# A change to a kernel

A Trainium2 kernel in raw Bass. Each change is traced through the code before it is run; then its result is given, and at the end why.

## The inputs

From the reference program:

~~~python
D_MODEL = 1024
BATCH = 1
SEQ = 256
DEPTH = 2
GRID_W = 64
CTX_LEN = 256
EPS = 1e-6
ROPE_BASE = 10000.0
QBLOCK = 128
N_MOD = 6
MLA_HEADS = 4
MLA_Q_RANK = 256
MLA_KV_RANK = 128
MLA_NOPE = 64
MLA_ROPE = 32
MLA_V = 64
MLA_SCALE = (MLA_NOPE + MLA_ROPE) ** -0.5
SWA_HEADS = 4
SWA_KV_HEADS = 2
SWA_HEAD_DIM = 64
SWA_WINDOW = 128
SWA_SCALE = SWA_HEAD_DIM ** -0.5
DIFF_HEADS = 4
DIFF_QK = 32
DIFF_V = 64
DIFF_SCALE = DIFF_QK ** -0.5
POOL_WINDOWS = (2, 4, 8, 16)
POOL_GROUP = 64
MIX_A = MLA_HEADS * MLA_V
MIX_B = SWA_HEADS * SWA_HEAD_DIM
MIX_C = DIFF_HEADS * DIFF_V
MIX_D = len(POOL_WINDOWS) * POOL_GROUP
D_MIX = MIX_A + MIX_B + MIX_C + MIX_D
IN_SIZES = (MLA_Q_RANK, MLA_KV_RANK, MLA_ROPE,
            SWA_HEADS * SWA_HEAD_DIM, SWA_KV_HEADS * SWA_HEAD_DIM, SWA_KV_HEADS * SWA_HEAD_DIM,
            2 * DIFF_HEADS * DIFF_QK, 2 * DIFF_HEADS * DIFF_QK, DIFF_HEADS * DIFF_V,
            MIX_D)
D_IN = sum(IN_SIZES)
N_EXPERT_GROUPS = 4
D_EXPERT = 512
def setup_inputs(seed: int = 0) -> dict:
    key = jax.random.key(seed)
    ks = jax.random.split(key, 24)
    f32 = jnp.float32
    def nrm(k, shape, scale):
        return jax.random.normal(k, shape, f32) * scale
    return {
        "x": nrm(ks[0], (BATCH, SEQ, D_MODEL), 1.0),
        "c": nrm(ks[1], (BATCH, D_MODEL), 1.0),
        "ctx": nrm(ks[2], (BATCH, CTX_LEN, D_MODEL), 1.0),
        "c_ctx": nrm(ks[3], (D_MODEL,), 1.0),
        "ada_w": nrm(ks[4], (DEPTH, D_MODEL, N_MOD * D_MODEL), 0.5 * D_MODEL ** -0.5),
        "ada_b": nrm(ks[5], (DEPTH, N_MOD * D_MODEL), 0.02),
        "norm_g": 1.0 + nrm(ks[6], (DEPTH, 4, D_MODEL), 0.05),
        "w_in": nrm(ks[7], (DEPTH, D_MODEL, D_IN), D_MODEL ** -0.5),
        "mla_q_gain": 1.0 + nrm(ks[8], (DEPTH, MLA_Q_RANK), 0.05),
        "mla_kv_gain": 1.0 + nrm(ks[9], (DEPTH, MLA_KV_RANK), 0.05),
        "mla_w_uq": nrm(ks[10], (DEPTH, MLA_Q_RANK, MLA_HEADS * (MLA_NOPE + MLA_ROPE)), MLA_Q_RANK ** -0.5),
        "mla_w_ukv": nrm(ks[11], (DEPTH, MLA_KV_RANK, MLA_HEADS * (MLA_NOPE + MLA_V)), MLA_KV_RANK ** -0.5),
        "swa_sink": nrm(ks[12], (DEPTH, SWA_HEADS), 0.5),
        "diff_lambda": nrm(ks[13], (DEPTH, 4, DIFF_QK), 0.1),
        "diff_subln": 1.0 + nrm(ks[14], (DEPTH, DIFF_V), 0.05),
        "pool_w": nrm(ks[15], (DEPTH, len(POOL_WINDOWS), POOL_GROUP, POOL_GROUP), POOL_GROUP ** -0.5),
        "pool_scale": 1.0 + nrm(ks[16], (DEPTH, MIX_D), 0.1),
        "w_out": nrm(ks[17], (DEPTH, D_MIX, D_MODEL), D_MIX ** -0.5),
        "router_gw": nrm(ks[18], (DEPTH, D_MODEL, N_EXPERT_GROUPS), D_MODEL ** -0.5),
        "router_gb": nrm(ks[19], (DEPTH, N_EXPERT_GROUPS), 0.01),
        "router_ew": nrm(ks[20], (DEPTH, D_MODEL, N_EXPERTS), D_MODEL ** -0.5),
        "router_eb": nrm(ks[21], (DEPTH, N_EXPERTS), 0.01),
        "exp_w_gu": nrm(ks[22], (DEPTH, N_EXPERTS, D_MODEL, 2 * D_EXPERT), D_MODEL ** -0.5),
        "exp_w_down": nrm(ks[23], (DEPTH, N_EXPERTS, D_EXPERT, D_MODEL), D_EXPERT ** -0.5),
    }
def setup_inputs(seed=0):
    import zlib
    import numpy as np
    out = dict(_drawn_inputs(seed))
    spreads = {}
    factors = {'mla_kv_gain': 8.0,
     'swa_sink': 64.0,
     'router_gb': 3.499,
     'diff_subln': 5.161,
     'router_eb': 5.585}
    for name, (base, spread) in spreads.items():
        noise = np.random.default_rng([zlib.crc32(name.encode()), seed]).standard_normal(out[name].shape)
        drawn = base * np.exp(spread * noise) if base else spread * noise
        out[name] = jnp.asarray(drawn.astype(out[name].dtype))
    for name, factor in factors.items():
        out[name] = (out[name] * factor).astype(out[name].dtype)
    return out
~~~

## The kernel

This version passes the check below. Parts that the changes do not touch are left out, as marked.

~~~python
import concourse.bass as bass
from concourse import mybir
from contextlib import ExitStack
import numpy as np
F32 = mybir.dt.float32
BF16 = mybir.dt.bfloat16
I32 = mybir.dt.int32
ALU = mybir.AluOpType
ACT = mybir.ActivationFunctionType
AX = mybir.AxisListType
ds = bass.ds
P = 128
D = 1024
KD = D // P
SEQ = 256
NTOK = 512
DEPTH = 2
GRID_W = 64
EPS = 1e-6
HEADS = 4
# ... lines 21 to 25 left out
DIFF_QK = 32
DIFF_SCALE = DIFF_QK ** -0.5
N_EXP, N_GRP, PER_GRP, F_EXP = 16, 4, 4, 512
BLK = 32
MORE = NTOK // BLK - 1
QUADS = P // BLK
MAXBLK = (2 * NTOK + N_EXP * (BLK - 1)) // BLK
COLS = MAXBLK + 3
LAM_INIT = [0.8 - 0.6 * float(np.exp(-0.3 * L)) for L in range(DEPTH)]
# ... lines 35 to 39 left out
CST = {}
# ... lines 41 to 46 left out
        CST[name] = (cols, cols + a.shape[1])
# ... lines 48 to 57 left out
        rows = SEQ // GRID_W
# ... lines 59 to 86 left out
    put("earlier", np.tile((np.arange(4)[None, :] < np.arange(4)[:, None]).reshape(1, 16), (P, 1)))
# ... lines 88 to 108 left out
    def mark(self, family, *keys, by=1):
        self.count[family] = self.count.get(family, 0) + by
        for key in keys:
            assert key not in self.where, key
            self.where[key] = (family, self.count[family])
        return self.sem(family), by
    def name(self, family, key):
        self.where[key] = (family, self.count[family])
    def at(self, *key):
        if self.known is None:
            return self.sem("unknown"), 1
        family, n = self.known.where[key]
        return self.sem(family), n
    def bank(self, *job):
        return (self.known or self).bank_of.get(job, 0)
def hybrid_block(nc, A, out, known=None):
    ctx = ExitStack()
    with ctx:
        M = Marks(nc, ctx, known)
        mark, at, sem = M.mark, M.at, M.sem
        def sb(name, shape, dt=F32):
            return ctx.enter_context(nc.sbuf_tensor(name, shape, dt))
# ... lines 131 to 137 left out
        W = [sb(f"weights{i}", [P, EXP_W]) for i in range(2)]
        stage = [W[i // 3][:, i % 3 * 4 * D:(i % 3 + 1) * 4 * D] for i in range(6)]
        x_tok = sb("x_tok", [P, 4, D])
        hT = sb("hT", [P, KD, NTOK])
        R1 = sb("R1", [P, 4 * D])
        rows = R1[:, :].rearrange("p (t d) -> p t d", t=4)
        mixT = hT
        spare_w = sb("spare_w", [P, 4 * D])
        def part(region, lo, n, s=None, **kw):
# ... lines 147 to 200 left out
        ckv = part(lat, 2 * NTOK, NTOK)
        kr = part(lat, 3 * NTOK, NTOK)
# ... lines 203 to 217 left out
        ada_sb = part(spare_w, o + 3 * NTOK, NTOK)
        cst = sb("cst", [P, CST["loaded"][1]])
# ... lines 220 to 227 left out
        vecT = sb("vecT", [P, 74])
        ada_bT = sb("ada_bT", [P, 96])
        c_sb = sb("c_sb", [P, 2, KD])
        c_t = sb("c_t", [P, 2, KD])
        silu_c = sb("silu_c", [P, KD, 32])
        mod = [sb(f"mod{L}", [P, 48, 2]) for L in range(DEPTH)]
        amp = [sb(f"amp{L}", [P, 4, KD, 2]) for L in range(DEPTH)]
        rt_b = sb("rt_b", [P, DEPTH, 20])
        neg_sink = sb("neg_sink", [P, DEPTH * 4])
        dl = sb("dl", [P, DEPTH, 4, DIFF_QK])
# ... lines 238 to 240 left out
        subln = sb("subln", [P, DEPTH, 64])
# ... lines 242 to 274 left out
        psum = ctx.enter_context(nc.psum_tensor("psum", [P, 8, 512], F32))
        RING, B_SUM, B_ADA = range(6), 6, 7
# ... lines 277 to 280 left out
        ident = C("ident")
# ... lines 282 to 297 left out
        def landed_lo(L, triple, place):
            if place:
                return (triple + (L * uses(place) + 1)) * 16
            first = isinstance(triple, int) and triple == 0
# ... lines 302 to 304 left out
        def turned_before(L, u):
            first = 2 * (len(units(L)) // 3)
# ... lines 307 to 317 left out
        TILES = {"cq0": (0, 0), "cq1": (P, 0), "ckv": (C_CKV, 1), "kr": (C_KR, 1), "bk": (C_BK - C_BQ, 1), "bq0": (0, 0),
                 "bq1": (0, 0), "dq0": (0, 0), "dq1": (P, 0), "dk0": (C_DK - C_DQ, 1), "dk1": (C_DK - C_DQ + P, 1),
                 "u0": (C_U - C_DV, 0), "u1": (C_U - C_DV + P, 0)}
        VALUES = {"bv": (P, range(4)), "dv0": (256, range(2)), "dv1": (256, range(2, 4))}
        ROPES = [{"kr": (kr[64:96, 0:SEQ], "diff", 64, 96), "qr": (qr[:, 0:SEQ], "diff", 0, P), "bk": (bks[L][:, 0:SEQ], "swa", 0, P)} for L in range(DEPTH)]
        for L in range(DEPTH):
            for j in range(2):
# ... lines 325 to 331 stand in the diff
        stage1 = [(("in", 1, 0), 3), (("ada", 1, 4), 1), (("in", 1, 1), 4), (("ada", 1, 5), 2), (("in", 1, 2), 5),
                  (("ada", 1, 6), 0), (("ada", 1, 7), 2), (("in", 1, 3), 3), (("ada", 1, 8), 0), (("ada", 1, 9), 4),
                  (("ada", 1, 10), 0), (("ada", 1, 11), 4), (("out", 1, 0), 3), (("out", 1, 1), 5)]
        items += [it for it, _ in stage1]
        item_no = {it: n for n, it in enumerate(items)}
        first_buffers = {("ada", 0, 0): 0, ("ada", 0, 1): 1, ("ada", 0, 2): 2, ("ada", 0, 3): 5, ("ada", 0, 4): 0,
                         ("ada", 0, 5): 0, ("ada", 0, 6): 0, ("in", 0, 0): 3, ("in", 0, 1): 5, ("in", 0, 2): 4, ("in", 0, 3): 3}
        buffers, n = [], 0
        for it in items[:n_stage0]:
            if it in first_buffers:
                buffers.append(first_buffers[it])
            else:
                buffers.append(4 - n % 2)
                n += 1
# ... lines 346 to 351 stand in the diff
            if kind == "in":
                a, b = IN_CHUNKS[i]
                return A["w_in"][L].rearrange("(k p) n -> p k n", p=P)[:, :, a:b]
            return A["w_out"][L].rearrange("(k p) n -> p k n", p=P)[:, :, i * 512:(i + 1) * 512]
        def staged(it):
            kind, L, i = it
            b = stage[buffers[item_no[it]]]
# ... lines 359 to 366 left out
        def _(pe):
            last_read = {}
            taken = {}
            def reuse(bank, key):
                if bank in last_read:
                    pe.wait_ge(*at(*last_read[bank]))
                last_read[bank] = key
                taken[bank] = len(M.where) + len(taken) / 10
            def take(*job, banks=RING):
                bank = min(banks, key=lambda x: taken.get(x, -1))
                reuse(bank, ("read",) + job)
                M.bank_of[job] = bank
                return psum[:, bank, :]
# ... lines 380 to 385 left out
            def ada_item(S, it):
                _, L, i = it
                pe.wait_ge(*at("staged", item_no[it]))
                r, kk = i // 4, i % 4
                if kk == 0:
                    reuse(B_ADA, ("ada_sb", L, r))
                w = staged(it)
                for k2 in range(2):
                    k = 2 * kk + k2
                    for g in range(4):
# ... lines 396 to 401 stand in the diff
                for g in range(4):
                    mm = nc.tensor.matmul(psum[32 * g:32 * g + 32, B_ADA, :], ones[:, 0:32], ada_acc[:, g * 512:(g + 1) * 512],
                                          start=True, stop=True, skip_group_check=True)
                mm.then_inc(*mark(S, ("ada_sum", L, r)))
            def ada_turn(S, L, r):
                pe.wait_ge(*at("ada_sb", L, r))
                t = take("adaT", L, r)
                for q in range(4):
                    mm = nc.tensor.transpose(t[:, q * P:(q + 1) * P], ada_sb[:, q * P:(q + 1) * P], ident)
# ... lines 411 to 419 stand in the diff
                        if name in ("bq0", "bq1"):
                            for b in range(2):
                                c0 = b * P + int(name[2]) * 64
                                mm = nc.tensor.matmul(t[64 * b:64 * b + 64, lo:hi], w[:, k, c0:c0 + 64], hT[:, k, lo:hi],
                                                      start=(k == 0), stop=(k == KD - 1), skip_group_check=True)
                        elif name == "kr":
                            for g in range(lo // P, hi // P):
                                mm = nc.tensor.matmul(t[MLA_ROPE * g:MLA_ROPE * (g + 1), 0:P], w[:, k, col:col + MLA_ROPE],
                                                      hT[:, k, g * P:(g + 1) * P], start=(k == 0), stop=(k == KD - 1), skip_group_check=True)
                        else:
                            mm = nc.tensor.matmul(t[:, lo:hi], w[:, k, col:col + P], hT[:, k, lo:hi],
                                                  start=(k == 0), stop=(k == KD - 1))
                    return mm
                for c, names in enumerate((("cq0", "cq1", "ckv", "kr"), ("bk", "bv", "bq0", "bq1"),
                                           ("dq0", "dk0", "dq1", "dk1"), ("dv0", "dv1", "u0", "u1"))):
# ... lines 435 to 440 stand in the diff
                        turn_combined("pe_comb1", L, 1)
                        t = {name: take(name, L) for name in ("ckv", "kr")}
                        for lo in (0, SEQ):
                            for name in ("ckv", "kr"):
                                mm = tile(name, w, t[name], lo, lo + SEQ)
                                if lo:
                                    used = [("used", item_no[it])] if name == "kr" else []
                                    mm.then_inc(*mark(S, ("filled", name, L), *used))
                        continue
                    for name in names:
# ... lines 451 to 460 left out
                        used = [("used", item_no[it])] if name == names[-1] else []
                        mm.then_inc(*mark(S, ("filled", name, L), *used))
# ... lines 463 to 598 left out
                        nc.tensor.transpose(t[0:64, 0:P], row_src[:, :], ident).then_inc(*mark(S, ("filled", "rowT", L)))
# ... lines 600 to 632 left out
            def out_some(L, tt, half, banks=range(8)):
                it = ("out", L, half)
# ... lines 635 to 641 left out
            def out_diff(L, tt):
                pe.wait_ge(*at("mixT", L, tt))
                for half in range(2):
                    it = ("out", L, half)
# ... lines 646 to 648 left out
                    used = [("used", item_no[it])] if tt == tiles(L) - 1 else []
# ... lines 650 to 688 left out
                nc.tensor.matmul(t[:, 0:n], C("before"), chosen[:, 0:n], start=True, stop=False)
# ... lines 690 to 725 left out
                nc.tensor.matmul(t[:, 0:n], C("before"), chosen[:, 0:n], start=True, stop=False)
# ... lines 727 to 870 left out
            def turn_combined(S, L, s):
                for tt in (2 * s, 2 * s + 1):
                    pe.wait_ge(*at("xs", L, tt))
                for kk in range(KD // 2):
                    t = take("yT", L, s, kk)
                    for i in range(2):
                        k = 2 * kk + i
                        for tt in range(2):
                            mm = nc.tensor.transpose(t[:, (2 * i + tt) * P:(2 * i + tt + 1) * P],
                                                     yb[2 * s + tt][:, k * P:(k + 1) * P], ident)
# ... lines 881 to 903 stand in the diff
                    pe.wait_ge(*at("banks_out", L - 1))
                    turn_combined("pe_comb", L, 0)
                project(L)
                latent_projections(L)
                mix(L)
                project_out(L)
                if L == 0:
# ... lines 911 to 915 left out
        def small_weights(eng, L, S):
            for j in range(2):
                src = A["mla_w_uq"][L].rearrange("(j p) (h c) -> p j h c", p=P, h=HEADS)[:, j, :, :]
                for at_col, lo, hi in ((0, 0, MLA_NOPE), (2 * P, MLA_NOPE, MLA_QK)):
                    dst = w_uq[:, j, at_col:at_col + HEADS * (hi - lo)].rearrange("p (h c) -> p h c", h=HEADS)
                    eng.dma_start(dst, src[:, :, lo:hi]).then_inc(*mark(S, by=16))
            eng.dma_start(w_ukv[:, :], A["mla_w_ukv"][L]).then_inc(*mark(S, by=16))
            eng.dma_start(w_rt[:, :, 0:4], A["router_gw"][L].rearrange("(k p) n -> p k n", p=P)).then_inc(*mark(S, by=16))
            eng.dma_start(w_rt[:, :, 4:20], A["router_ew"][L].rearrange("(k p) n -> p k n", p=P)).then_inc(*mark(S, by=16))
            if L:
                eng.memset(w_pool[:, :, :], 0.0)
                for j in range(2):
                    ins = eng.memset(up[j][:, :, :], 0.0)
                ins.then_inc(*mark("g_pads", ("pads", L)))
            eng.wait_ge(*at("pads", L))
            for g in range(4):
                lo = 64 * (g % 2)
                eng.dma_start(w_pool[lo:lo + 64, g // 2, lo:lo + 64], A["pool_w"][L, g])\
                    .then_inc(*mark(S, *([("small_w", L)] if g == 3 else []), by=16))
        def read(eng, *job):
            eng.wait_ge(*at("filled", *job))
            return psum[:, M.bank(*job), :]
        @block.scalar
        def _(act):
# ... lines 940 to 974 left out
            def modulate_combined(L, s):
                S = f"act_mod{L}{s}"
                act.wait_ge(*at("amp", L, 0))
                for kk in range(KD // 2):
                    src = read(act, "yT", L, s, kk)
                    for i in range(2):
                        k = 2 * kk + i
                        a(hT[:, k, s * SEQ:(s + 1) * SEQ], src[:, i * SEQ:(i + 1) * SEQ], ACT.Identity,
                          scale=amp[L][:, 0, k, s:s + 1], bias=mod[L][:, k, s:s + 1])\
# ... lines 984 to 999 left out
                    keys = [("read", "kr", L), ("tile", L, "kr")] if g == 3 else []
# ... lines 1001 to 1012 left out
                        .then_inc(*mark(S, ("read", f"bq{j}", L), ("tile", L, f"bq{j}")))
# ... lines 1014 to 1043 left out
                a(qr[:, 0:SEQ], src[:, 0:SEQ], ACT.Copy, scale=MLA_SCALE).then_inc(*mark(S, ("read", "qr", L), ("tile", L, "qr")))
# ... lines 1045 to 1058 left out
            def mix(L):
# ... lines 1060 to 1062 left out
                def softmax(u):
# ... lines 1064 to 1071 left out
                    for v in range(2 if kind == "diff" else 1):
                        if v == 1 and U[u - 1][0] == "diff":
                            act.wait_ge(*at("prob", L, u - 1))
                        a((prob[u % (AHEAD + 1)] if v == 0 else prob2)[:, 0:nk], read(act, "s", L, u, v)[:, 0:nk], ACT.Exp,
                          bias=s_[:, v:v + 1], accum_out=s_[:, 2 + v:3 + v])\
# ... lines 1077 to 1216 left out
            def combine_last():
                S, L = "act_comb1", 1
                for tt in range(2):
                    sums = psum[:, 4:8, tt * 256:(tt + 1) * 256]
                    ins = a(yb[tt].rearrange("p (j c) -> p j c", j=4), sums, ACT.Square, accum_out=rs[:, 20, tt:tt + 1])
                ins.then_inc(*mark(S, ("y_sq", L)))
                act.wait_ge(*at("y_sq", L))
                a(rs[:, 21, 0:2], rs[:, 20, 0:2], ACT.Ln, scale=1.0 / D, bias=C("eps")).then_inc(*mark(S, ("y_ln", L)))
                act.wait_ge(*at("y_ln", L))
                a(rs[:, 22, 0:2], rs[:, 21, 0:2], ACT.Exp, scale=-0.5).then_inc(*mark(S, ("y_rstd", L)))
            def combine(L):
                S, nt = f"act_comb{L}", tiles(L)
                def y_stats(tt):
# ... lines 1230 to 1232 left out
                    a(rs[:, 21, tt:tt + 1], rs[:, 20, tt:tt + 1], ACT.Ln, scale=1.0 / D, bias=C("eps")).then_inc(*mark(S, ("y_ln", L, tt)))
                    act.wait_ge(*at("y_ln", L, tt))
                    a(rs[:, 22, tt:tt + 1], rs[:, 21, tt:tt + 1], ACT.Exp, scale=-0.5).then_inc(*mark(S, ("y_rstd", L, tt)))
# ... lines 1236 to 1244 left out
            with nc.allow_non_contiguous_dma(reason="small vectors"):
                act.dma_start(c_sb[:, 0, :], A["c"].rearrange("o (p k) -> p (o k)", p=P)).then_inc(*mark("dma_c", by=16))
                act.dma_start(c_sb[:, 1, :], A["c_ctx"].rearrange("(p k) -> p k", p=P)).then_inc(*mark("dma_c", ("c",), by=16))
                lo, hi = CST["soon"]
                act.dma_start(cst[:, lo:hi], A["constants"][:, lo:hi]).then_inc(*mark("dma_soon", ("soon",), by=16))
                for i, (lo, src) in enumerate([
                        (0, A["norm_g"].rearrange("l i (k p) -> (l i k) p", p=P)),
                        (64, A["mla_q_gain"].rearrange("l (k p) -> (l k) p", p=P)),
                        (68, A["mla_kv_gain"]),
                        (70, A["pool_scale"].rearrange("l (k p) -> (l k) p", p=P))]):
# ... lines 1255 to 1289 stand in the diff
                    act.wait_ge(*at("lam_dots"))
                    a(dlp[:, :, :, 0:1].rearrange("p a b c -> p (a b c)"), dls[:, :], ACT.Exp).then_inc(*mark("act_lam", ("lam_exp",)))
                mix(L)
                project_out(L)
                route(L)
                act.preload_act_table(ACT.Silu)
                if L == 0:
                    experts(L)
# ... lines 1298 to 1303 left out
        def _(v):
            tt_, ts, stt = nc.vector.tensor_tensor, nc.vector.tensor_scalar, nc.vector.scalar_tensor_tensor
            red = nc.vector.tensor_reduce
            def ada_rows(S, L, r):
                if L and r:
                    v.wait_ge(*at("ada_sum", L, r))
                else:
                    v.wait_ge(*at("used", item_no[("ada", L, 4 * r + 3)]))
                if (L, r) != (0, 0):
                    v.wait_ge(*at("filled", "adaT", *((L, r - 1) if r else (L - 1, 2))))
                nc.vector.tensor_copy(ada_sb[:, :], psum[:, B_ADA, :]).then_inc(*mark(S, ("ada_sb", L, r)))
            def ada_fold(S, L, r):
                for k in range(KD):
                    it = ("ada", L, 4 * r + k // 2)
                    w, c = staged(it)[:, k % 2, :, :].rearrange("p g n -> p (g n)"), silu_c[:, k, 0:1]
                    used = [("used", item_no[it])] if k % 2 else []
                    if k % 2 == 0:
                        v.wait_ge(*at("staged", item_no[it]))
                    if k == 0:
                        ts(ada_acc, w, c, None, ALU.mult).then_inc(*mark(S, ("fold", L, r, k)))
                    else:
                        v.wait_ge(*at("fold", L, r, k - 1))
                        stt(ada_acc, w, c, ada_acc, ALU.mult, ALU.add)\
                            .then_inc(*mark(S, ("fold", L, r, k), *used, *([("folded", L, r)] if k == KD - 1 else [])))
            def ada_columns(S, L, r):
                t = read(v, "adaT", L, r).rearrange("p (q g c) -> p q g c", q=4, g=4)
                for q in range(4):
                    dst = mod[L][:, r * 16:(r + 1) * 16, :].rearrange("p (g q) s -> p q g s", q=4)[:, q, :, :]
                    b = ada_bT[:, L * 48 + r * 16:L * 48 + (r + 1) * 16].rearrange("p (g q) -> p q g", q=4)[:, q, :]
                    ins = tt_(dst, t[:, q, :, 0:2], b.unsqueeze(2).to_broadcast([P, 4, 2]), ALU.add)
                ins.then_inc(*mark(S, ("read", "adaT", L, r)))
                v.wait_ge(*at("read", "adaT", L, r))
                def gains(i):
                    return vecT[:, L * 32 + i * 8:L * 32 + i * 8 + 8].unsqueeze(2).to_broadcast([P, 8, 2])
                if r == 0:
                    stt(amp[L][:, 0, :, :], mod[L][:, 8:16, :], 1.0, gains(0), ALU.add, ALU.mult).then_inc(*mark(S, ("amp", L, 0)))
                elif r == 1:
                    tt_(amp[L][:, 1, :, :], mod[L][:, 16:24, :], gains(1), ALU.mult).then_inc(*mark(S, ("amp", L, 1)))
                else:
                    tt_(amp[L][:, 3, :, :], mod[L][:, 40:48, :], gains(3), ALU.mult)
                    stt(amp[L][:, 2, :, :], mod[L][:, 32:40, :], 1.0, gains(2), ALU.add, ALU.mult).then_inc(*mark(S, ("amp", L, 2)))
            roped = []
            def rope(S, L, name):
# ... lines 1347 to 1353 left out
                if name[:2] == "bq":
                    for b in range(2):
                        r = slice(64 * b, 64 * b + 64)
                        ins = tt_(bqz[L][r, 2 * b + int(name[2]), 0:SEQ], rope_c[i][r, :], rope_s[i][r, :], ALU.add)
# ... lines 1358 to 1378 left out
            def rope_late(S, L, name):
                rope(S, L, name)
                if name[:2] == "dq":
                    j, nq = int(name[2]), q_tokens(L)
                    v.wait_ge(*at("roped", L, name))
                    for c in (1, 2, 3, 0):
                        ins = ts(dqs[L][:, j, c, 0:SEQ], dqs[L][:, j, 0, 0:SEQ], C("quarter")[:, c:c + 1], None, ALU.mult)
# ... lines 1386 to 1389 left out
            def mix(L):
# ... lines 1391 to 1393 left out
                def maxima(u):
# ... lines 1395 to 1401 left out
                    for j in range(2 if kind == "diff" else 1):
                        ins = red(s_[:, j:j + 1], read(v, "s", L, u, j)[:, 0:nk], AX.X, ALU.max, negate=True)
                    if kind == "swa":
                        ins.then_inc(*mark(S, ("smax", L, u)))
                        v.wait_ge(*at("smax", L, u))
                        ins = tt_(s_[:, 0:1], s_[:, 0:1], neg_sink[:, L * 4 + h:L * 4 + h + 1], ALU.min)
# ... lines 1408 to 1478 left out
            def add_out(L):
# ... lines 1480 to 1494 left out
                    nc.vector.tensor_copy(hT[:, 4:8, tt * P:(tt + 1) * P], src).then_inc(*mark(S, ("read", "xt", L, tt, 1), ("xT", L, tt, 1)))
                def scale(tt):
# ... lines 1497 to 1499 left out
                    dst, x_, amp_ = h_scaled[tt % 2], x_tok[:, tt, :], amp2_row
                    if L:
                        dst = h_last[tt].rearrange("p (k c) -> p c k", k=KD)
# ... lines 1503 to 1541 left out
            def route(L):
# ... lines 1543 to 1594 left out
                if L == 0:
                    first = read(v, "s0", L)
# ... lines 1597 to 1619 left out
                for off, src in ((T_NB, nb32[:, 1:17]), (T_START, start32[:, 0:16]), (T_CUM, start32[:, 1:17]), (T_TOTAL, start32[:, 16:17])):
                    ins = ts(tabs[L][:, off:off + src.shape[1]], src, 1.0 / BLK, None, ALU.mult)
# ... lines 1622 to 1641 left out
                        nc.vector.tensor_copy(slot_table[:, :, which], read(v, job, L)[:, 0:COLS]).then_inc(*mark(S, ("read", job, L)))
# ... lines 1643 to 1681 left out
            def combine_last():
# ... lines 1683 to 1685 left out
                for tt in range(2):
                    dst = ya[tt].rearrange("p (j c) -> p j c", j=4)
# ... lines 1688 to 1715 left out
            def combine(L):
                S, nt = f"v_comb{L}", tiles(L)
                def add(tt):
# ... lines 1719 to 1723 left out
                def add_to_x(tt):
# ... lines 1725 to 1728 left out
                    dst = x_tok[:, tt, :] if L == 0 else ya[tt]
# ... lines 1730 to 1739 left out
            def scale_rows(S, L, tt, dst):
                v.wait_ge(*at("x_rstd", L, tt))
                ts(dst, x_tok[:, tt, :], rs[:, 29, tt:tt + 1], None, ALU.mult).then_inc(*mark(S, ("xs", L, tt)))
            def shared_rows():
                S = "v_rows"
                v.wait_ge(*at("rows", DEPTH - 1))
# ... lines 1746 to 1749 left out
                for L in range(DEPTH):
                    ins = tt_(dlp[:, L, :, :], d[:, L, :, 0, :], d[:, L, :, 1, :], ALU.mult)
                ins.then_inc(*mark(S, ("lam_prod",)))
                v.wait_ge(*at("lam_prod"))
                red(dls[:, :], dlp[:, :, :, :].rearrange("p l a c -> p (l a) c"), AX.X, ALU.add).then_inc(*mark(S, ("lam_dots",)))
                v.wait_ge(*at("lam_exp"))
                for L in range(DEPTH):
                    ins = stt(neg_lam[:, L:L + 1], dlp[:, L, 1, 0:1], -LAM_INIT[L], dlp[:, L, 0, 0:1], ALU.add, ALU.subtract)
                ins.then_inc(*mark(S, ("neg_lam",)))
            S0 = "v_start"
            nc.vector.memset(silu_c[:, :, :], 0.0).then_inc(*mark(S0, ("silu_zero",)))
            v.wait_ge(*at("c_exp"))
            ts(c_t[:, :, :], c_t[:, :, :], 1.0, None, ALU.add).then_inc(*mark(S0, ("c1",)))
            v.wait_ge(*at("c1"))
            nc.vector.reciprocal(c_t[:, :, :], c_t[:, :, :]).then_inc(*mark(S0, ("c2",)))
            v.wait_ge(*at("c2"))
            v.wait_ge(*at("silu_zero"))
            tt_(silu_c[:, :, 0:2].rearrange("p k s -> p s k"), c_sb[:, :, :], c_t[:, :, :], ALU.mult).then_inc(*mark(S0, ("silu_c",)))
            for tt in range(4):
                scale_rows(S0, 0, tt, rows[:, tt, :])
            nc.vector.memset(ones[:, :], 1.0).then_inc(*mark(S0, ("ones",)))
            for j in range(2):
                nc.vector.memset(up[j][:, :, :], 0.0)
            nc.vector.memset(w_pool[:, :, :], 0.0).then_inc(*mark(S0, ("pads", 0)))
            nc.vector.memset(nb32[:, 0:1], 0.0)
# ... lines 1775 to 1787 stand in the diff
            for L in range(DEPTH):
                if L:
                    v.wait_ge(*at("filled", "yT", 1, 0, KD // 2 - 1))
                    ada_fold("v_seam", 1, 1)
                latents(L)
                if L == 0:
                    shared_rows()
                mix(L)
# ... lines 1796 to 1804 left out
        def _(g_):
            gt = nc.gpsimd.tensor_tensor
            def zero_queries(L):
                g_.wait_ge(*at("filled", "ckv", L))
                if L:
                    g_.wait_ge(*at("used", item_no[("ada", 1, 4)]))
# ... lines 1811 to 1847 left out
            def vectors(L):
# ... lines 1849 to 1858 left out
                    g_.wait_ge(*at("filled", "lg", L - 1, tiles(L - 1) - 1))
                for s in range(2):
                    gt(w_rta[:, s, :, :], w_rt[:, :, :], amp[L][:, 2, :, s].unsqueeze(2).to_broadcast([P, KD, 20]), ALU.mult)
                    ins = gt(w_rtb[:, :, s, :], w_rt[:, :, :], mod[L][:, 24:32, s].unsqueeze(2).to_broadcast([P, KD, 20]), ALU.mult)
# ... lines 1863 to 1869 left out
            def route(L):
# ... lines 1871 to 1877 left out
                for tt in range(nt):
# ... lines 1879 to 1890 left out
                    dst = h_out.rearrange("p (a k r) -> p a r k", a=QUADS, k=KD)
# ... lines 1892 to 1906 left out
            def experts(L):
# ... lines 1908 to 1965 left out
                for tt in range(q_tokens(L) // P):
                    for which, dst in ((0, ya[tt]), (1, yb[tt])):
                        g_.indirect_dma_start(dst, None, y_rows,
                                              bass.IndirectOffsetOnAxis(ap=spos[:, which * (q_tokens(L) // P) + tt:which * (q_tokens(L) // P) + tt + 1], axis=0))\
                            .then_inc(*mark(f"dma_y{tt}{which}", ("yb" if which else "ya", L, tt), by=16))
# ... lines 1971 to 1974 left out
            g_.wait_ge(*at("staged", item_no[("in", 0, 3)]))
            lo, hi = CST["zeros"]
            for place in range(4):
                for half in range(2):
                    g_.dma_start(y_rows.rearrange("(p n) (h d) -> p n h d", p=P, h=2)[:, 3 * place:3 * place + 3, half, :],
                                 A["constants"][:, lo:hi].unsqueeze(1).to_broadcast([P, 3, D // 2])).then_inc(sem(f"y_rest{place}0"), 16)
            g_.wait_ge(*at("const"))
# ... lines 1982 to 1990 left out
                else:
                    experts_last()
        @block.sync
        def _(sp):
            def load(n):
                it = items[n]
                buf = buffers[n]
# ... lines 1998 to 2005 stand in the diff
                dn = A["exp_w_down"][L].rearrange("e (p k) n -> e p k n", p=P)
                def pick(x):
                    return x[e] if isinstance(e, int) else x[ds(e, 1), :, :, :].squeeze(0)
                dst = pieces[place][piece].rearrange("p (k n) -> p k n", k=4)
                src = {"lo": pick(gu)[:, 0:4, :], "hi": pick(gu)[:, 4:8, :], "dn": pick(dn)}[piece]
                sp.dma_start(dst, src).then_inc(sem(f"w_{piece}{place}"), 16)
            sp.dma_start(x_tok[:, 0:2, :], A["x"][0].rearrange("(t p) d -> p t d", p=P)).then_inc(*mark("dma_x0", ("x_rows", 0), by=16))
            sp.dma_start(x_tok[:, 2:4, :], A["ctx"][0].rearrange("(t p) d -> p t d", p=P)).then_inc(*mark("dma_x1", ("x_rows", 1), by=16))
            load(0)
            for L in range(DEPTH):
                lo, hi = (1, n_stage0) if L == 0 else (n_stage0, len(items))
                if L:
                    cum = sp.value_load(tabs[L - 1][0:1, T_CUM + N_EXP - 3:T_CUM + N_EXP - 2], min_val=1, max_val=MAXBLK)
                    sp.wait_ge(sem(f"{DONE['lo']}{L - 1}"), cum)
                    sp.sem_inc(sem("sp_hold"), 1)
                    load(lo)
                    for done in (DONE["hi"], DONE["dn"]):
                        sp.wait_ge(sem(f"{done}{L - 1}"), cum)
                        sp.sem_inc(sem("sp_hold"), 1)
                    total = sp.value_load(tabs[L - 1][0:1, T_TOTAL:T_TOTAL + 1], min_val=N_EXP, max_val=MAXBLK)
                    sp.wait_ge(sem(f"y_done{L - 1}"), total)
                    sp.sem_inc(sem("sp_hold"), 1)
                    for key in ("ya", "yb"):
                        sp.wait_ge(*at(key, L - 1, 1))
                    lo += 1
                for n in range(lo, hi):
                    if items[n] == ("ada", 1, 6):
# ... lines 2033 to 2038 stand in the diff
                    load_piece(L, 1, 1, "hi")
                sp.wait_ge(*at("filled", "o", L, per - 1))
                load_piece(L, 0, 0, "lo")
                sp.wait_ge(*at("filled", "o", L, 2 * per - 1))
                load_piece(L, 0, 0, "hi")
                if L == 0:
                    sp.wait_ge(*at("filled", "s", L, last, 1))
                    load_piece(L, 1, 1, "dn")
                sp.wait_ge(*at("filled", "o", L, last))
                sp.wait_ge(*at("filled", "pool", L, 1))
                load_piece(L, 0, 0, "dn")
                for n in (hi - 2, hi - 1):
                    sp.wait_ge(*at("used", n))
                for piece in (("lo", "dn") if L else ("lo", "hi")):
                    load_piece(L, 1, 1, piece)
                sp.wait_ge(*at("filled", "lg", L, tiles(L) - 1))
                for tt in range(tiles(L)):
                    sp.wait_ge(*at("h_tile" if L else "h_stored", L, tt))
                load_piece(L, 2, 2, "lo")
                if L == 0:
                    sp.wait_ge(sem(f"gathered0{L}"), 16)
# ... lines 2060 to 2062 left out
                sp.dma_start(extra[:, :].rearrange("p (k n) -> p k n", k=4), first_half).then_inc(sem("w_extra"), 16)
                sp.wait_ge(*at("tab", L))
                def next_expert(triple, place):
                    cum = sp.value_load(tabs[L][0:1, ds(triple * 3 + (T_CUM - 3 + place), 1)], min_val=1, max_val=MAXBLK)
                    for piece, done in DONE.items():
                        if isinstance(triple, int) and (place, piece) == (0, "lo") and triple < 3:
# ... lines 2069 to 2071 left out
                            sp.wait_ge(sem(f"{done}{L}"), cum0)
                        else:
                            sp.wait_ge(sem(f"{done}{L}"), cum)
# ... lines 2075 to 2090 left out
def kernel(**inputs):
# ... lines 2092 to 2103 left out
    _, counts = build(None)
    nc, _ = build(counts)
    r = _run(nc, [arrays], core_ids=[0])
    return r.results[0]["out_0_dram"]
~~~

## The check

Each version is built for the chip and then run in the instruction-level simulator with its race detector on. The run must end, and the outputs must be finite and agree with the reference within bounds. A version can fail by a data race, a semaphore race, a deadlock, NaN or inf, wrong values, a read of memory that it has not written, or a refusal by the build. The simulator fills memory that was never written with NaN and refuses most reads of bytes that still belong to an earlier tile.

## Change 1, to the kernel above

~~~diff
--- before.py
+++ after.py
@@ -325,7 +325,7 @@
                 ROPES[L][f"bq{j}"] = (bqs[L][:, j, 0:SEQ], "swa", 0, P)
                 ROPES[L][f"dq{j}"] = (dqs[L][:, j, 0, 0:SEQ], "diff", 0, P)
                 ROPES[L][f"dk{j}"] = (dks[L][:, j, 0:SEQ], "diff", 0, P)
-        items = [("ada", 0, i) for i in range(4)] + [("in", 0, i) for i in range(3)]
+        items = [("ada", 0, 0), ("ada", 0, 1), ("in", 0, 0), ("ada", 0, 2), ("ada", 0, 3), ("in", 0, 1), ("in", 0, 2)]
         items += [("ada", 0, 4), ("in", 0, 3)] + [("ada", 0, i) for i in range(5, 12)] + [("ada", 1, i) for i in range(4)]
         items += [("out", 0, i) for i in range(2)]
         n_stage0 = len(items)
@@ -346,6 +346,10 @@
         buffers += [buf for _, buf in stage1]
         def stage_source(it):
             kind, L, i = it
+            if kind == "ada" and (L, i // 4) == (0, 0):
+                half, j = i // 2, i % 2
+                first = A["ada_w"][L].rearrange("(p k) n -> p k n", k=KD)[:, 4 * j:4 * j + 4, 0:2048]
+                return [first[:, :, v * D + half * 512:v * D + half * 512 + 512] for v in range(2)]
             if kind == "ada":
                 r, kk = i // 4, i % 4
                 return A["ada_w"][L].rearrange("(p k) n -> p k n", k=KD)[:, 2 * kk:2 * kk + 2, r * 2048:(r + 1) * 2048]
@@ -396,6 +400,25 @@
                         mm = nc.tensor.matmul(psum[32 * g:32 * g + 32, B_ADA, :], silu_c[:, k, :], w[:, k2, g, :],
                                               start=(k == 0), stop=(k == 7), skip_group_check=True)
                 mm.then_inc(*mark(S, ("used", item_no[it])))
+            def ada_half(S, it):
+                _, L, i = it
+                half, j = i // 2, i % 2
+                pe.wait_ge(*at("staged", item_no[it]))
+                if j == 0:
+                    reuse(B_ADA, ("ada_sb", L, 0, half))
+                w = stage[buffers[item_no[it]]].rearrange("p (v k c n) -> p k v c n", v=2, k=4, c=2)
+                for k4 in range(4):
+                    k = 4 * j + k4
+                    for g in range(4):
+                        mm = nc.tensor.matmul(psum[32 * g:32 * g + 32, B_ADA, half * 256:(half + 1) * 256], silu_c[:, k, :], w[:, k4, g // 2, g % 2, :],
+                                              start=(k == 0), stop=(k == 7), skip_group_check=True)
+                mm.then_inc(*mark(S, ("used", item_no[it])))
+            def turn_half(S, half):
+                pe.wait_ge(*at("ada_sb", 0, 0, half))
+                t = take("adaT", 0, 0, half)
+                for q in range(2):
+                    mm = nc.tensor.transpose(t[:, q * P:(q + 1) * P], ada_sb[:, half * 256 + q * P:half * 256 + (q + 1) * P], ident)
+                mm.then_inc(*mark(S, ("filled", "adaT", 0, 0, half), *([("filled", "adaT", 0, 0)] if half else [])))
             def ada_sum(S, L, r):
                 pe.wait_ge(*at("folded", L, r))
                 reuse(B_ADA, ("ada_sb", L, r))
@@ -411,9 +434,9 @@
                 mm.then_inc(*mark(S, ("filled", "adaT", L, r)))
             def project(L):
                 S, nq = f"pe_in{L}", q_tokens(L)
-                def tile(name, w, t, lo, hi):
+                def tile(name, w, t, lo, hi, ks=range(KD)):
                     col, _ = TILES[name]
-                    for k in range(KD):
+                    for k in ks:
                         if name in ("cq0", "ckv"):
                             for s in range(lo // SEQ, hi // SEQ):
                                 pe.wait_ge(*at("h", L, s, k))
@@ -435,6 +458,19 @@
                     it = ("in", L, c)
                     pe.wait_ge(*at("staged", item_no[it]))
                     w = staged(it)
+                    if c == 0 and L == 0:
+                        t = {name: take(name, L) for name in names}
+                        tile("cq0", w, t["cq0"], 0, NTOK, range(4))
+                        tile("cq1", w, t["cq1"], 0, NTOK, range(4))
+                        ada_half(S + "_half", ("ada", 0, 2))
+                        tile("ckv", w, t["ckv"], 0, NTOK, range(4))
+                        ada_half(S + "_half", ("ada", 0, 3))
+                        tile("kr", w, t["kr"], 0, NTOK, range(4))
+                        turn_half(S + "_turn", 1)
+                        for name in names:
+                            used = [("used", item_no[it])] if name == names[-1] else []
+                            tile(name, w, t[name], 0, NTOK, range(4, KD)).then_inc(*mark(S, ("filled", name, L), *used))
+                        continue
                     if c == 0 and L:
                         for name in ("cq0", "cq1"):
                             tile(name, w, take(name, L), 0, SEQ).then_inc(*mark(S, ("filled", name, L)))
@@ -881,23 +917,25 @@
                     mm.then_inc(*mark(S, ("filled", "yT", L, s, kk)))
             S0 = "pe_start"
             pe.wait_ge(*at("soon"))
-            for tt in range(4):
-                pe.wait_ge(*at("xs", 0, tt))
-            for k in range(KD):
-                t = take("x0", k)
-                for tt in range(4):
-                    mm = nc.tensor.transpose(t[:, tt * P:(tt + 1) * P], rows[:, tt, k * P:(k + 1) * P], ident)
-                mm.then_inc(*mark(S0, ("filled", "x0", k)))
+            def turn_x(ks):
+                for k in ks:
+                    t = take("x0", k)
+                    for tt in range(4):
+                        mm = nc.tensor.transpose(t[:, tt * P:(tt + 1) * P], rows[:, tt, k * P:(k + 1) * P], ident)
+                    mm.then_inc(*mark(S0, ("filled", "x0", k)))
             pe.wait_ge(*at("silu_c"))
-            ada_item(S0 + "_ada0", ("ada", 0, 0))
+            ada_half(S0 + "_ada", ("ada", 0, 0))
             pe.wait_ge(*at("vec_rows"))
             t = take("vec")
             nc.tensor.transpose(t[:, 0:74], vec_rows[0:74, :], ident[0:74, 0:74])
             nc.tensor.transpose(t[:, P:P + 96], bias_rows[0:96, :], ident[0:96, 0:96])\
                 .then_inc(*mark(S0 + "_vec", ("filled", "vec")))
-            for i in range(1, 4):
-                ada_item(S0 + "_ada", ("ada", 0, i))
-            ada_turn(S0 + "_turn", 0, 0)
+            ada_half(S0 + "_ada", ("ada", 0, 1))
+            for tt in range(4):
+                pe.wait_ge(*at("xs", 0, tt))
+            turn_x(range(4, KD))
+            turn_half(S0 + "_turn", 0)
+            turn_x(range(4))
             pe.wait_ge(*at("ones"))
             for L in range(DEPTH):
                 if L:
@@ -1255,35 +1293,23 @@
                     act.dma_start(vec_rows[lo:lo + src.shape[0], :], src).then_inc(*mark("dma_vec", by=16))
                 act.dma_start(bias_rows[0:96, :], A["ada_b"].rearrange("l (m p) -> (l m) p", p=P))\
                     .then_inc(*mark("dma_vec", ("vec_rows",), by=16))
-            def rest_of_loads():
-                with nc.allow_non_contiguous_dma(reason="small vectors"):
-                    _, lo = CST["soon"]
-                    act.wait_ge(*at("staged", item_no[("in", 0, 0)]))
-                    act.dma_start(cst[:, lo:], A["constants"][:, lo:CST["loaded"][1]]).then_inc(*mark("dma_const", ("const",), by=16))
-                    small_weights(act, 0, "dma_small0")
-                    for L in range(DEPTH):
-                        for dst, src in ((rt_b[:, L, 0:4], A["router_gb"][L]), (rt_b[:, L, 4:20], A["router_eb"][L]),
-                                         (neg_sink[:, L * 4:L * 4 + 4], A["swa_sink"][L]),
-                                         (dl[:, L, :, :].rearrange("p a b -> p (a b)"), A["diff_lambda"][L].rearrange("a b -> (a b)")),
-                                         (subln[:, L, :], A["diff_subln"][L])):
-                            act.dma_start(dst, src.partition_broadcast(P)).then_inc(*mark("dma_rows", by=16))
-                        M.name("dma_rows", ("rows", L))
             act.wait_ge(*at("c"))
             a(c_t[:, :, :], c_sb[:, :, :], ACT.Exp, scale=-1.0).then_inc(*mark("act_start", ("c_exp",)))
             act.wait_ge(*at("soon"))
             for tt in range(4):
                 act.wait_ge(*at("x_rows", tt // 2))
                 norm_stats(0, tt, part(lat, 0, D))
-            for k in range(KD):
+            for k in range(4, KD):
                 copy("act_start", hT[:, k, :], ("x0", k))
-            act.wait_ge(*at("amp", 0, 0))
-            for k in range(KD):
-                act.wait_ge(*at("read", "x0", k))
-                a(hT[:, k, 0:SEQ], hT[:, k, 0:SEQ], ACT.Identity, scale=amp[0][:, 0, k, 0:1], bias=mod[0][:, k, 0:1])\
-                    .then_inc(*mark("act_mod00", ("h", 0, 0, k)))
+            for half in range(2):
+                act.wait_ge(*at("amp", 0, 0, half))
+                for k in range(4 * half, 4 * half + 4):
+                    if half:
+                        act.wait_ge(*at("read", "x0", k))
+                    src = hT[:, k, 0:SEQ] if half else read(act, "x0", k)[:, 0:SEQ]
+                    a(hT[:, k, 0:SEQ], src, ACT.Identity, scale=amp[0][:, 0, k, 0:1], bias=mod[0][:, k, 0:1])\
+                        .then_inc(*mark("act_mod00", ("h", 0, 0, k), *([] if half else [("read", "x0", k)])))
             for L in range(DEPTH):
-                if L == 0:
-                    rest_of_loads()
                 project(L)
                 latent_projections(L)
                 if L == 0:
@@ -1775,13 +1801,27 @@
             t = read(v, "vec")
             nc.vector.tensor_copy(vecT[:, :], t[:, 0:74])
             nc.vector.tensor_copy(ada_bT[:, :], t[:, P:P + 96]).then_inc(*mark(S0, ("read", "vec")))
-            ada_rows(S0, 0, 0)
-            ada_columns(S0, 0, 0)
-            v.wait_ge(*at("amp", 0, 0))
-            for k in range(KD):
-                v.wait_ge(*at("read", "x0", k))
-                ts(hT[:, k, SEQ:NTOK], hT[:, k, SEQ:NTOK], amp[0][:, 0, k, 1:2], mod[0][:, k, 1:2], ALU.mult, ALU.add)\
-                    .then_inc(*mark(S0, ("h", 0, 1, k)))
+            for half in range(2):
+                v.wait_ge(*at("used", item_no[("ada", 0, 2 * half + 1)]))
+                c = slice(half * 256, half * 256 + 256)
+                nc.vector.tensor_copy(ada_sb[:, c], psum[:, B_ADA, c]).then_inc(*mark(S0, ("ada_sb", 0, 0, half)))
+                t = read(v, "adaT", 0, 0, half)[:, 0:2 * P].rearrange("p (q v c x) -> p q v c x", q=2, v=2, c=2)
+                for q in range(2):
+                    dst = mod[0][:, 0:16, :].rearrange("p (v h c q) s -> p h q v c s", v=2, h=2, c=2)[:, half, q, :, :, :]
+                    b = ada_bT[:, 0:16].rearrange("p (v h c q) -> p h q v c", v=2, h=2, c=2)[:, half, q, :, :]
+                    ins = tt_(dst, t[:, q, :, :, 0:2], b.unsqueeze(3).to_broadcast([P, 2, 2, 2]), ALU.add)
+                ins.then_inc(*mark(S0, ("read", "adaT", 0, 0, half)))
+                v.wait_ge(*at("read", "adaT", 0, 0, half))
+                k4 = slice(4 * half, 4 * half + 4)
+                stt(amp[0][:, 0, k4, :], mod[0][:, 8 + 4 * half:12 + 4 * half, :], 1.0, vecT[:, k4].unsqueeze(2).to_broadcast([P, 4, 2]),
+                    ALU.add, ALU.mult).then_inc(*mark(S0, ("amp", 0, 0, half)))
+                v.wait_ge(*at("amp", 0, 0, half))
+                for k in range(4 * half, 4 * half + 4):
+                    if half:
+                        v.wait_ge(*at("read", "x0", k))
+                    src = hT[:, k, SEQ:NTOK] if half else read(v, "x0", k)[:, SEQ:NTOK]
+                    ts(hT[:, k, SEQ:NTOK], src, amp[0][:, 0, k, 1:2], mod[0][:, k, 1:2], ALU.mult, ALU.add)\
+                        .then_inc(*mark(S0, ("h", 0, 1, k)))
             v.wait_ge(*at("const"))
             nc.vector.tensor_copy(band[:, :], C("band"))
             nc.vector.tensor_copy(ident16[:, :], ident).then_inc(*mark("v_band", ("band",)))
@@ -1998,8 +2038,25 @@
                 if buf in buffers[:n] and it not in [("in", 1, i) for i in range(3)]:
                     last = max(i for i in range(n) if buffers[i] == buf)
                     sp.wait_ge(*at("used", last))
+                if it[0] == "ada" and it[1:] < (0, 4):
+                    for v, src in enumerate(stage_source(it)):
+                        sp.dma_start(stage[buf][:, v * 2048:(v + 1) * 2048].rearrange("p (k n) -> p k n", k=4), src)\
+                            .then_inc(*mark(f"dma_stage{buf}", *([("staged", n)] if v else []), by=16))
+                    return
                 dst = staged(it) if it[0] != "ada" else stage[buf].rearrange("p (k c) -> p k c", k=2)
                 sp.dma_start(dst, stage_source(it)).then_inc(*mark(f"dma_stage{buf}", ("staged", n), by=16))
+            def small_loads():
+                with nc.allow_non_contiguous_dma(reason="small vectors"):
+                    _, lo = CST["soon"]
+                    sp.dma_start(cst[:, lo:], A["constants"][:, lo:CST["loaded"][1]]).then_inc(*mark("dma_const", ("const",), by=16))
+                    small_weights(sp, 0, "dma_small0")
+                    for L in range(DEPTH):
+                        for dst, src in ((rt_b[:, L, 0:4], A["router_gb"][L]), (rt_b[:, L, 4:20], A["router_eb"][L]),
+                                         (neg_sink[:, L * 4:L * 4 + 4], A["swa_sink"][L]),
+                                         (dl[:, L, :, :].rearrange("p a b -> p (a b)"), A["diff_lambda"][L].rearrange("a b -> (a b)")),
+                                         (subln[:, L, :], A["diff_subln"][L])):
+                            sp.dma_start(dst, src.partition_broadcast(P)).then_inc(*mark("dma_rows", by=16))
+                        M.name("dma_rows", ("rows", L))
             DONE = {"lo": "lo_done", "hi": "gu_done", "dn": "y_done"}
             def load_piece(L, e, place, piece):
                 gu = A["exp_w_gu"][L].rearrange("e (p k) n -> e p k n", p=P)
@@ -2033,6 +2090,8 @@
                         for tt in range(4):
                             sp.wait_ge(*at("x", 0, 2, tt))
                     load(n)
+                    if items[n] == ("in", 0, 2):
+                        small_loads()
                 last, per = len(units(L)) - 1, len(units(L)) // 3
                 if L:
                     sp.wait_ge(*at("used", item_no[("ada", 1, 11)]))
~~~

### Trace

1. Hunks in order.
- `items`: `("in",0,0)` moves to index 2; the first four ada items sit at 0, 1, 3, 4; in1 is 5, in2 is 6.
- `stage_source`: the first four ada items become two [P,4,512] sources.
- `ada_half`, `turn_half`: new; they write halves of bank `B_ADA`, and `adaT` in a ring bank.
- `tile` gains `ks`; chunk 0 of layer 0 runs k 0-3, with ada items 2 and 3 in between its tiles, then k 4-7.
- PE start: x0 turns reordered to 4-7, then 0-3.
- Scalar: `rest_of_loads` removed; x0 0-3 is modulated from PSUM.
- Vector: two half passes over `ada_sb`, `mod`, `amp`, `hT`.
- Sync: two DMAs per early ada item; `small_loads` follows in2.

2. Do the staged bytes match the weights used? The DMA puts v at `stage[buf][:, v*2048:(v+1)*2048]`, as 4 rows of 512. The reader's `"p (v k c n) -> p k v c n"` with 2·4·2 gives n=256, and 2·4·2·256 = 4096, the stage width. Quadrant g=2v+c therefore holds ada column v·1024 + half·512 + c·256 + n. For item 3, half=1, j=1, k runs 4..7 on both sides. The sources and operands agree.

3. Does the result reach the right `mod` entry? `turn_half` puts column q·128+j of `ada_sb` on partition j and partition 32g+x in the free dimension, so `"p (q v c x)"` is right with x=32. The entry is m = 8v+4·half+2c+q, which is the destination's `(v h c q)`. The bias view has the same order, and all three operands are [P,2,2,2]. `amp` reads `mod[0][:, 8+4*half:12+4*half]`, exactly v=1 of that half, with `vecT[:, k4]`. For half 0 the shifts are m=0..3, also written in that half.

4. Can half 1 spoil half 0 in bank 7? `start=(k == 0)` clears the written-bits of the whole bank in each 32-partition quadrant, as the Trainium skill's PSUM page states. But `reuse(B_ADA, ("ada_sb", L, 0, half))` makes half 1 wait for `("ada_sb",0,0,0)`, Vector's copy of columns 0:256, and that half had already finished its k=7. Vector reads half 1 only after `used` of ada item 3. The next `ada_item` waits `("ada_sb",0,0,1)`. Nothing is left accumulating when the bits clear.

5. Ring banks by hand. `vec` takes 0; x0 4,5,6,7 take 1,2,3,4; adaT half 0 takes 5. Then x0 0 takes 0 after `("read","vec")`, and x0 1,2,3 take 1,2,3 after the Scalar copies of x0 4,5,6. Chunk 0 takes cq0=4, cq1=5, ckv=0, kr=1. adaT half 1 takes 2.

6. For k 0-3 `("read","x0",k)` is marked by Scalar alone, while Vector also reads `[:, SEQ:NTOK]` of that bank. Can PE overwrite bank 0 under Vector's read? The take for ckv waits only Scalar's mark. Its first write, however, comes after `tile("cq0", ..., range(4))`, which waits `("h",0,s,k)` for s=0,1 and k=0..3; Vector marks `("h",0,1,k)` on the instruction that reads x0 k. The cq0 tile itself writes bank 4, whose x0 7 only Scalar read, and cq1's bank 5 is covered by `("read","adaT",0,0,0)`. Bank 2 for adaT half 1 comes later still. Bank 3, taken by chunk 1, also follows those h waits. All the overwrites are ordered.

7. The two reads of x0 0-3 by Scalar and Vector are not ordered with each other: the same bank and quadrants, disjoint columns, both after `filled` and `amp` half 0. The PSUM page says that on silicon even read against read in one bank and quadrant can collide. Neither access writes, so the values do not depend on order; whether the simulator's detector reports two reads is not determined by the printed lines. This stays a risk under B.

8. Is there a wait cycle? Scalar copies x0 4-7, which PE turns after ada items 0,1 and all `xs`. Vector then forms half 0 from `turn_half(…,0)`. PE turns x0 0-3; both engines produce h 0-3. PE runs k 0-3, ada items 2 and 3, and waits in `turn_half(…,1)` for Vector's copy, which needs only `used` of item 3. Vector reaches it after its four half-0 modulations. h 4-7 follow, then k 4-7. On Sync, in1 shares buffer 5 with ada item 3 and waits for its `used`, which needs no later load; in2 goes to an untouched buffer 4; `small_loads` follows and waits only on `pads`, an early Vector memset. Vector's `const` wait comes after both halves, so it withholds nothing that Sync needs. The chain ends.

9. Accumulation with split k: cq0, cq1, ckv and kr own banks 4, 5, 0, 1, start only at k=0 and stop at k=7. The groups between them write 7 and 2. kr's four groups occupy separate quadrants. No foreign start reaches an open group.

10. hT: Scalar's copies of k 4-7 mark `("read","x0",k)`, on which both engines wait before modulating half 1 in place, on disjoint token columns. For k 0-3 the first write to hT is the modulated one, and cq0's h waits cover PE's reads. `mod` half 1 begins at entry 4, clear of the entries 0-3 that Scalar may still be reading as bias. `ada_sb` half 1 is columns 256:512 while PE turns 0:256.

11. Semaphores: each split load raises `dma_stage{buf}` twice by 16, and `staged` names only the second, so the wait is the full 32. The skill's DMA page warns that a shared semaphore misleads at partial counts; the full count of both is safe. Buffer 5 goes on to 48 only after `used` of item 3. No key is marked twice: `("filled","adaT",0,0)` comes once, at half 1, where `ada_rows(0,1)` needs it. The new families add a little to the semaphore count; the total is left out.

12. Waits that left with `rest_of_loads`: Scalar lost `staged` of in0 and the `pads` wait. If Scalar later writes the padded `up` tiles, it has since waited `amp` half 0, which Vector marks after the pads memset in the same family. The small loads are issued after `used` of ada item 3, hence after Scalar's statistics and Vector's earlier work. `("amp",0,0)` and `("ada_sb",0,0)` no longer exist; the printed uses of those patterns run for other layers or rounds. Any use in left-out lines cannot be judged.

13. Weighing: layout, accumulation, bank reuse and load order all hold. The riskiest new access is Vector's read of x0 0-3 with a release marked only by Scalar; cq0's waits on `("h",0,1,k)` close its overwrite. What remains is the concurrent read pair of step 7, possible but not shown to be an error. The forecast is a pass.

Verdict before the run: it passes the check (chance of passing: 73 in 100).

### Result

The version failed with a data race.

~~~text
PsumBankConflict: PSUM bank conflict (core 0): DVE READ(psum) and the earlier Activation READ(psum) both use PSUM bank 0, partitions 0-31, and nothing orders them: the earlier instruction is Activation instruction #26 and engine DVE is only synchronized with Activation instructions through #21.
Prior Instruction I-6093 : ACT Activation wait:S[pe_start]>=5 out=[dt.float32@hT_set:[[4096, 128], [1, 256]]] in=[dt.float32@psum_set:[[4096, 128], [1, 256]], dt.float32@mod0_set:[[96, 128], [1, 1]], dt.float32@amp0_set:[[64, 128], [1, 1]], 0] func=ActivationFunctionType.Identity  update:S[act_mod00]++1
Current Instruction I-7837 : DVE TensorScalarPtr wait:S[pe_start]>=5 out=[dt.float32@hT_set+256:[[4096, 128], [1, 256]]] in=[dt.float32@psum_set+256:[[4096, 128], [1, 256]], dt.float32@amp0_set+1:[[64, 128], [1, 1]], dt.float32@mod0_set+1:[[96, 128], [1, 1]]] op0=AluOpType.mult reverse0=False op1=AluOpType.add reverse1=False apply_transpose=False is_tensor_scalar_addr=False is_scalar_tensor_tensor=False is_tensor_tensor_scan=False negate_second_output=False  update:S[v_start]++1
~~~

## Trying a fix

Step 7 left this fault as an open risk. The message settles it: in bank 0, DVE's `TensorScalarPtr` from `psum_set+256` and Activation #26 from columns 0:256 both wait only `pe_start` at 5, while DVE has observed Activation through #21. The other three k share it; `if half:` skips the needed `("read", "x0", k)` wait.

~~~diff
--- before.py
+++ after.py
@@ -1818,6 +1818,5 @@
                 v.wait_ge(*at("amp", 0, 0, half))
                 for k in range(4 * half, 4 * half + 4):
-                    if half:
-                        v.wait_ge(*at("read", "x0", k))
+                    v.wait_ge(*at("read", "x0", k))
                     src = hT[:, k, SEQ:NTOK] if half else read(v, "x0", k)[:, SEQ:NTOK]
                     ts(hT[:, k, SEQ:NTOK], src, amp[0][:, 0, k, 1:2], mod[0][:, k, 1:2], ALU.mult, ALU.add)\
~~~

Vector now reads each x0 bank only after Scalar's Identity on that bank has completed, for all four k of half 0. Scalar needs only `filled` and `amp` half 0 there, so no cycle arises. Vector becomes the bank's last reader, and the `("h", 0, 1, k)` waits in cq0 still precede PE's overwrites. No semaphore or space is added. A second fault in left-out lines, or in the moved small loads, remains the main risk. Chance of passing: 82 in 100.

The patched version passed the check.

The pass confirms that Vector's `read` wait on x0 0-3 removes the conflict on those banks; the patched version was not run on a chip. It cures the fault: each bank's second read follows the first. It gives up the overlap of the two reads of one bank. The wait that the message prints on both instructions is `pe_start` at 5; before them both engines also waited for `("amp", 0, 0, half)`, which does not order the two reads against each other. No other printed place needs mending.

## Why change 1 failed

Two engines may not access one PSUM bank and 32-partition quadrant at once, reads against reads included: the message and the Trainium skill's PSUM page both give this rule. Before the change Scalar alone read x0 from PSUM, through `copy`. A chip is exposed too: the page measured Scalar-read with Vector-read raising `PSUM_COLLISION`, disjoint columns included, with wrong data in the colliding readers. This kernel was not run on a chip.

The trace in hindsight. Step 7 went wrong. It found the very pair and cited the page's warning, then wrote "Neither access writes, so the values do not depend on order". The same page says the opposite: colliding readers mostly get wrong data. It left the detector undetermined; the run shows that it reports two reads, and the check fails on a data race.

The printed code was enough to see the hazard: no `wait_ge` orders `src = hT[:, k, 0:SEQ] if half else read(act, "x0", k)[:, 0:SEQ]` against Vector's counterpart. In the removed lines both engines modulated from `hT`, after waiting for `("read", "x0", k)`; the patched version restores that wait on Vector for half 0.

Step 6's closing holds, but only for PE's overwrite of the banks. Step 13 then ranked that closed access above the open one. The bank run of step 5 agrees with the message on x0 0.

To carry over. When a change makes two engines access one PSUM bank and 32-partition quadrant, check that something orders the two accesses, even at disjoint columns; the bank and quadrant decide, and a pair of reads conflicts too.
